# A change to a kernel

A Trainium2 kernel in raw Bass. Each change is traced through the code before it is run; then its result is given, and at the end why.

## The inputs

From the reference program:

~~~python
D_MODEL = 1024
BATCH = 1
SEQ = 512
DEPTH = 1
DEC_BATCH = 8
DEC_SEQ = 16
PAST_LEN = 1024
CHUNK = 64
EPS = 1e-6
SSM_EXPAND = 2
SSM_INNER = SSM_EXPAND * D_MODEL
SSM_HEADDIM = 64
SSM_HEADS = SSM_INNER // SSM_HEADDIM
SSM_GROUPS = 4
SSM_STATE = 128
CONV_WIDTH = 4
CONV_DIM = SSM_INNER + 2 * SSM_GROUPS * SSM_STATE
ATTN_HEADS = 16
ATTN_KV_HEADS = 2
HEAD_DIM = 64
ATTN_REP = ATTN_HEADS // ATTN_KV_HEADS
ATTN_WIDTH = ATTN_HEADS * HEAD_DIM
IDX_HEADS = 8
IDX_DIM = 64
IDX_SCALE = (IDX_HEADS * IDX_DIM) ** -0.5
TOPK_MAX = 256
Q_BLOCK = 128
MOE_GROUPS = 4
EXPERTS_PER_GROUP = 8
N_EXPERTS = MOE_GROUPS * EXPERTS_PER_GROUP
EXPERT_FF = 256
TOPK_IN_GROUP = 2
N_BRANCHES = 2
PROJ_SIZES = (SSM_INNER, CONV_DIM, SSM_HEADS,
              ATTN_WIDTH, ATTN_KV_HEADS * HEAD_DIM, ATTN_KV_HEADS * HEAD_DIM,
              IDX_HEADS * IDX_DIM, IDX_DIM, IDX_HEADS,
              N_BRANCHES * D_MODEL)
PROJ_WIDTH = 9064
~~~

The reference program's inputs, by name, type and shape:

~~~text
x_prompt: float32 [1, 512, 1024]
x_sample: float32 [8, 16, 1024]
cache_k: float32 [8, 1024, 2, 64]
cache_v: float32 [8, 1024, 2, 64]
cache_kidx: float32 [8, 1024, 64]
state_conv: float32 [8, 3, 3072]
state_ssm: float32 [8, 32, 64, 128]
norm_mix_g: float32 [1024]
w_in: float32 [1024, 9064]
conv_w: float32 [4, 3072]
conv_b: float32 [3072]
dt_bias: float32 [32]
A_log: float32 [32]
D_skip: float32 [32]
ssm_norm_g: float32 [2048]
w_ssm_out: float32 [2048, 1024]
w_attn_out: float32 [1024, 1024]
w_o: float32 [1024, 1024]
norm_moe_g: float32 [1024]
w_router_group: float32 [1024, 4]
b_router_group: float32 [4]
w_router_expert: float32 [1024, 32]
b_router_expert: float32 [32]
w1: float32 [32, 1024, 256]
w3: float32 [32, 1024, 256]
w2: float32 [32, 256, 1024]
norm_final_g: float32 [1024]
~~~

## The kernel

This version passes the check below. Parts that the changes do not touch are left out, as marked.

~~~python
from contextlib import ExitStack
import concourse.bass as bass
from concourse import mybir
F32 = mybir.dt.float32
I32 = mybir.dt.int32
ALU = mybir.AluOpType
ACT = mybir.ActivationFunctionType
AX = mybir.AxisListType
P = 128
D = 1024
KD = D // P
TP = 512
SB, SQ = 8, 16
T = TP + SB * SQ
TH = T // 2
NT = T // P
SMP = NT - 1
PAST = 1024
KEYS = PAST + SQ
SP = SB // 2
KJ = PAST // P
# ... lines 22 to 27 left out
AH, AKV, HD = 16, 2, 64
AR = AH // AKV
# ... lines 30 to 37 left out
PAIRS = SMP * AR
ATT_SCALE = HD ** -0.5
MG, ME = 4, 8
NE = MG * ME
FF = 256
SLOTS = 64
TAIL = (2 * T - 1) // SLOTS
# ... lines 45 to 62 left out
SK, SV, SKI, SWI, SDT, SW = 0, 128, 256, 320, 328, 360
# ... lines 64 to 69 left out
        self.job, self.turn = {}, {}
        self.full, self.free = [0] * 8, [0] * 8
        self.last = [None] * 8
    def add(self, key, pool, readers=1, width=1):
        assert key not in self.job, key
        i = self.turn.get(pool, 0)
        self.turn[pool] = i + 1
        b = pool[i % len(pool)]
        before = sorted({self.last[c] for c in range(b, b + width) if self.last[c]})
        self.full[b] += 1
        self.free[b] += readers
        for c in range(b, b + width):
            self.last[c] = (b, self.free[b])
        self.job[key] = (b, self.full[b], before, self.free[b])
# ... lines 84 to 86 left out
    def add(self, key, used, parts):
        s = len(self.order) % self.slots
        self.loads[s] += 16 * len(parts)
        self.job[key] = (s, self.loads[s])
        self.order.append((key, used, parts))
def plan_banks():
# ... lines 93 to 96 left out
    for tt in range(NT + 1):
# ... lines 98 to 128 left out
    for c in range(2):
        for t in range(2 if c == 0 else 4, 4 * c + 4):
            b.add(("q", t), (2, 3, 4, 5, 6, 7))
# ... lines 132 to 145 stand in the diff
                b.add(("ds", s, g), (0, 3), width=3)
        if s + 1 < SB:
# ... lines 148 to 159 left out
                    b.add((what, n, c, h), any8)
    six = (0, 1, 2, 3, 4, 5)
# ... lines 162 to 178 stand in the diff
    return b
def plan_group(b, g):
    lo, hi = (0, 1, 2, 3), (4, 5, 6, 7)
# ... lines 182 to 189 left out
        for tt in range(NT):
# ... lines 191 to 230 left out
    if g == GROUPS - 1:
        b.add(("yt", g), lo)
# ... lines 233 to 244 stand in the diff
                 w_router_expert, b_router_expert, w1, w3, w2, norm_final_g,
                 y_prompt, y_sample, k_prompt, v_prompt, kidx_prompt, conv_prompt, ssm_prompt,
# ... lines 247 to 250 left out
    def cols(a, n, at=0):
# ... lines 252 to 281 left out
    with ExitStack() as ctx:
        def sb(name, shape, dtype=F32):
            return ctx.enter_context(nc.sbuf_tensor(name, shape, dtype))
        def sem(name):
            return ctx.enter_context(nc.semaphore(name))
# ... lines 287 to 294 left out
        adm_idx, adm_att = sb("adm_idx", [P, P]), sb("adm_att", [P, P])
# ... lines 296 to 318 left out
        ssq = sb("ssq", [P, 6, 8])
        wring = sb("wring", [P, 3, KD, 512])
        hT = sb("hT", [P, KD, T])
        kvtm = sb("kvtm", [P, NT, SW])
        oT = sb("oT", [P, KD, T])
        hTf = hT[:].rearrange("p k t -> p (k t)")
        oTf = oT[:].rearrange("p k t -> p (k t)")
        arena = sb("arena", [P, 27030])
        class Arena:
            def __init__(self, base, at=0):
                self.base, self.at = base, at
            def take(self, *shape):
                n = 1
                for s in shape:
                    n *= s
                v = self.base[:, self.at:self.at + n]
                self.at += n
                assert self.at <= self.base.shape[1], self.at
                if len(shape) == 1:
                    return v
                names = "abcd"[:len(shape)]
                return v.rearrange(f"p ({' '.join(names)}) -> p {' '.join(names)}",
                                   **{names[i]: shape[i] for i in range(len(shape))})
        keep = Arena(arena)
        kT, qs = keep.take(T), keep.take(SB, KD, SQ)
        bias_p = [None] + [keep.take(P * (i + 1)) for i in range(1, 4)]
# ... lines 345 to 381 left out
        a3 = Arena(arena, kept)
        ptN, vnew = a3.take(2, P), a3.take(SB, P)
        assert a3.at <= a2_xs
        a3.at = a2_xs
        a3.take(8, T)
        bexp = a3.take(2, KEYS)
# ... lines 388 to 396 stand in the diff
        assert a4.at <= a2_xs
        a4.at = a2_xs
# ... lines 399 to 406 stand in the diff
        gm, tops, gexp = a5.take(NT), a5.take(NT, 8), a5.take(NT, MG)
        pick, own, best1, prod = a5.take(NE), a5.take(NE), a5.take(1), a5.take(2, NE)
        rs1 = a5.take(3, NT)
        hot = a5.take(2, NT, NE)
        cnt, csum = a5.take(NT, NE), a5.take(NT, NE)
        tmp_e, tabs = a5.take(2 * NT * NE), a5.take(3, NE)
        need, first_x, scan = a5.take(NE), a5.take(NE), a5.take(2, NE)
        rk, xk, qk, bk = (a5.take(2, NT) for _ in range(4))
        fills = a5.take((T - 1) // SLOTS)
        wr = a5.take(KD, MG + NE)
# ... lines 417 to 428 stand in the diff
        y_rows = nc.dram_tensor("y_rows", (4 * T, HD2), F32, kind="Internal").ap()
        x_full, y_full = (a.rearrange("(t h) d -> t (h d)", h=2) for a in (x_rows, y_rows))
        q_spill = nc.dram_tensor("q_spill", (P, KD, TP), F32, kind="Internal").ap()
        a_rows = nc.dram_tensor("a_rows", (NT, HEADS, P), F32, kind="Internal").ap()
        y_spill = nc.dram_tensor("y_spill", (P, 16, T), F32, kind="Internal").ap()
        full = [sem(f"full{i}") for i in range(8)]
        free = [sem(f"free{i}") for i in range(8)]
        slot_loaded = [sem(f"slot_loaded{i}") for i in range(3)]
        params_loaded, rows_loaded = sem("params_loaded"), sem("rows_loaded")
        tile_loaded = [sem(f"tile_loaded{i}") for i in range(NT)]
        consts, out_written = sem("consts"), sem("out_written")
        dve_chain, pool_chain = sem("dve_chain"), sem("pool_chain")
        def bank(key, width=1):
            b = banks.job[key][0]
            return psum[:, b * 512:(b + width) * 512]
        def pbank(i):
            return psum[:, i * 512:(i + 1) * 512]
        def claim(pe, key):
            for b, n in banks.job[key][2]:
                pe.wait_ge(free[b], n)
            return bank(key)
        def filled(ins, key):
            ins.then_inc(full[banks.job[key][0]], 1)
        def wait_full(eng, key):
            b, n, _, _ = banks.job[key]
            eng.wait_ge(full[b], n)
        def release(ins, key):
            ins.then_inc(free[banks.job[key][0]], 1)
        def wait_read(eng, key, short=0):
            b, _, _, n = banks.job[key]
            eng.wait_ge(free[b], n - short)
# ... lines 460 to 465 left out
        S = {name: sem(name) for name in (
            "ident_ready", "zeroed", "z_ready", "row_squares", "row_var", "row_std", "x_scaled",
            "a_row_ready", "wl_ready", "wsel_ready", "rel_used",
            "bias_ready", "dt_exp", "a_exp", "a_ready", "raw_ready", "conv_done",
# ... lines 470 to 476 stand in the diff
        st0_loaded = [sem(f"st0_loaded{i}") for i in range(4)]
        st0_written = [sem(f"st0_written{i}") for i in range(4)]
        decays_loaded = [sem(f"decays_loaded{i}") for i in range(3)]
        w2_loaded = [sem(f"w2_loaded{i}") for i in range(XS)]
        gathered_rows = [sem(f"gathered_rows{i}") for i in range(RS)]
        scattered = [sem(f"scattered{i}") for i in range(RS)]
        pair = {name: [sem(f"{name}{i}") for i in range(2)] for name in (
            "kx_loaded", "kb_loaded", "bexp_loaded", "vb_loaded", "xres_loaded", "cin_loaded")}
        def final_sp(sp, r):
            for tt in range(NT):
                for c in range(2):
                    sp.dma_start(ypart[:, tt, c, :], y_full[c * T + tt * P:c * T + (tt + 1) * P, :]) \
                        .then_inc(tile_loaded[tt], 16)
            for tt in range(NT):
                sp.wait_ge(S["fin_ready"], r * NT + tt + 1)
                dst = y_prompt[0, tt * P:(tt + 1) * P, :] if tt < SMP else y_sample.rearrange("b q d -> (b q) d")
                sp.dma_start(dst, sums[:, tt, :]).then_inc(S["y_written"], 16)
            sp.wait_ge(S["y_written"], 16 * NT * (r + 1))
        FINAL = ((0, 2), (2, 4), (4, 5))
        def final_act(act, r):
# ... lines 497 to 503 stand in the diff
        final_links = [0]
        def final_dve(dve, r):
            stt, tt_, ts_ = nc.vector.scalar_tensor_tensor, nc.vector.tensor_tensor, nc.vector.tensor_scalar
            def link(ins):
                final_links[0] += 1
                ins.then_inc(S["last_chain"], 1)
                dve.wait_ge(S["last_chain"], final_links[0])
            def scaled(i):
                a, b = FINAL[i]
                v, q, t = ssq[:, 4, a:b], ssq[:, 5, a:b], ssq[:, 2, a:b]
                dve.wait_ge(S["row_std"], 2 * NT + len(FINAL) * r + i + 1)
                link(nc.vector.reciprocal(q, q))
                link(tt_(t, q, q, ALU.mult))
                link(tt_(t, t, v, ALU.mult))
                link(ts_(t, t, -0.5, 1.5, ALU.mult, ALU.add))
                link(tt_(q, q, t, ALU.mult))
                for tt in range(a, b):
                    stt(out=sums[:, tt, :], in0=sums[:, tt, :], scalar=ssq[:, 5, tt:tt + 1], in1=fin_row, op0=ALU.mult,
                        op1=ALU.mult).then_inc(S["fin_ready"], 1)
            dve.wait_ge(S["fin_loaded"], 16)
            for i in range(len(FINAL) + 1):
                if i < len(FINAL):
                    for tt in range(*FINAL[i]):
                        dve.wait_ge(tile_loaded[tt], 16 + 32 * (r + 1))
                        link(stt(out=sums[:, tt, :], in0=ypart[:, tt, 0, :], scalar=wk[:, 0, tt:tt + 1],
                                 in1=x1[:, tt, :], op0=ALU.mult, op1=ALU.add))
                        stt(out=sums[:, tt, :], in0=ypart[:, tt, 1, :], scalar=wk[:, 1, tt:tt + 1],
                            in1=sums[:, tt, :], op0=ALU.mult, op1=ALU.add).then_inc(S["parts_added"], 1)
                if i > 0:
                    scaled(i - 1)
                if i < len(FINAL):
                    a, b = FINAL[i]
                    dve.wait_ge(S["row_squares"], 2 * NT + r * NT + b)
                    ts_(ssq[:, 4, a:b], ssq[:, 4, a:b], 1.0 / D, EPS, ALU.mult, ALU.add).then_inc(S["row_var"], 1)
# ... lines 538 to 542 left out
        def _(sp):
# ... lines 544 to 553 left out
            def load_decays(g, tt):
# ... lines 555 to 561 left out
                at = (tt % 3) * 1024
# ... lines 563 to 640 left out
            for s in range(SB + 1):
                if s < SB:
# ... lines 643 to 648 left out
                    for t in range(AR):
                        at = 32 * (s % 4) + SQ * (s // 4)
                        sp.dma_start(bexp[t * SQ:(t + 1) * SQ, s % 2, :], bias_s[at:at + SQ, :]) \
                            .then_inc(pair["bexp_loaded"][s % 2], 16)
                if s >= 1:
# ... lines 654 to 656 left out
                    sp.dma_start(vb[:, b % 2, :, :], cache_v[b].rearrange("(j p) g d -> p j (g d)", p=P)) \
                        .then_inc(pair["vb_loaded"][b % 2], 16)
# ... lines 659 to 661 left out
            def load13(e):
                for c, w in enumerate((w1, w3)):
                    sp.dma_start(w13[e % XS][:, c].rearrange("p k f -> p (k f)"),
                                 w[e].rearrange("(p k) f -> p (k f)", k=KD)).then_inc(w13_loaded[e % XS], 16)
            def load2(e):
                sp.dma_start(w2s[e % XS], w2[e].rearrange("(k p) n -> p k n", p=P)).then_inc(w2_loaded[e % XS], 16)
            sp.wait_ge(S["m_ready"], 8)
            wait_full(sp, ("b", 1, 3, 1))
# ... lines 670 to 692 stand in the diff
            for e in range(XS, NE):
                sp.wait_ge(S["up_full"], e - XS + 1)
                load13(e)
                sp.wait_ge(S["dn_full"], e - XS + 1)
                load2(e)
# ... lines 698 to 706 left out
        def _(pool):
            n = [0]
            def link(ins):
                n[0] += 1
                ins.then_inc(pool_chain, 1)
                pool.wait_ge(pool_chain, n[0])
# ... lines 713 to 758 left out
            for g in range(GROUPS):
# ... lines 760 to 792 left out
                for u in range(2):
                    src, dst = (v.rearrange("p (r u q) -> p u r q", u=2, q=SQ)[:, u, :, :]
# ... lines 795 to 824 left out
            for i in range(4):
                pool.wait_ge(st0_written[i], 16 * ST0_USES[i])
# ... lines 827 to 837 stand in the diff
                pool.indirect_dma_start(rows_in[:, e % RS, :], None, x_rows[:, :],
                                        bass.IndirectOffsetOnAxis(ap=src_row[:, e:e + 1], axis=0),
                                        bounds_check=2 * T - 1, oob_is_err=False) \
                    .then_inc(gathered_rows[e % RS], 16)
            for e in range(RS):
                gather(e)
            pool.wait_ge(S["y_filled"], 64)
            pool.wait_ge(S["rows_ready"], 2)
            for e in range(NE):
# ... lines 847 to 849 left out
                pool.wait_ge(S["dn_read"], e + 1)
# ... lines 851 to 856 left out
        def ssd_pe(pe, g, product, turn, prompt, sample, halves):
            mm = nc.tensor.matmul
# ... lines 859 to 963 left out
            def new_states(half):
                outs = [claim(pe, ("sn", g, half, r)) for r in range(4)]
                for i in range(2):
                    j = 2 * half + i
                    for r in range(4):
                        rows = slice(32 * r, 32 * (r + 1))
# ... lines 970 to 1001 left out
            if g == GROUPS - 1:
                sample_rows_pe(pe, g, turn)
                w = wait_chunk(pe, ("wga", 0))
                for j in range(4):
# ... lines 1006 to 1018 stand in the diff
            for j in range(4):
                ins = turn(o[:, j * P:(j + 1) * P], ytmp[:, j * P:(j + 1) * P])
            filled(ins, ("yt", g))
        def squares_pe(pe, g):
            mm = nc.tensor.matmul
            pe.wait_ge(S["squares_added"], g + 1)
            for i, (a, b) in enumerate(((0, TP), (TP, T))):
                o = claim(pe, ("ss", g, i))
                filled(mm(o[:, 0:b - a], ones[:], ssrow[:, a:b], start=True, stop=True), ("ss", g, i))
# ... lines 1028 to 1065 stand in the diff
                    wait_read(pe, ("kc", s, 1))
                    for g in range(AKV):
                        claim(pe, ("ds", s, g))
                    for c in range(3):
                        for g in range(AKV):
                            rows = slice(HD * g, HD * (g + 1))
                            o = bank(("ds", s, g), 3)[:, 0:KEYS]
                            lo, hi = c * 512, min((c + 1) * 512, KEYS)
# ... lines 1074 to 1077 left out
                if s + 1 < SB:
                    pe.wait_ge(pair["kb_loaded"][(s + 1) % 2], 16 * ((s + 1) // 2 + 1))
# ... lines 1080 to 1117 left out
        def _(pe):
            mm = nc.tensor.matmul
# ... lines 1120 to 1123 left out
            def turn(out, in_, rows=P):
                return nc.tensor.transpose(out, in_, ident[0:rows, 0:rows])
# ... lines 1126 to 1182 left out
            for i in range(1, 4):
                for h in range(IH):
# ... lines 1185 to 1187 left out
                    rows = slice(HD * (h % 2), HD * (h % 2) + HD)
# ... lines 1189 to 1198 left out
            for b in range(SB):
                rows = slice(HD * (b % 2), HD * (b % 2) + HD)
# ... lines 1201 to 1274 left out
            def x1_half(t, n):
                o = claim(pe, ("x1", t, n))
                for k in range(KD):
                    if t == 0 and n == 0 and k >= 4:
                        pe.wait_ge(S["m_ready"], k + 1)
                    ins = mm(o, mrg[:, k, t * P:(t + 1) * P], ws[n][:, k, :], start=k == 0, stop=k == KD - 1)
                filled(ins, ("x1", t, n))
            def rows_turned(t, c):
                wait_read(pe, ("x1", t, c))
                o = claim(pe, ("h2", t, c))
                for k in range(4):
                    ins = turn(o[:, k * P:(k + 1) * P], x1[:, t, (4 * c + k) * P:(4 * c + k + 1) * P])
                filled(ins, ("h2", t, c))
            def router(t):
                if t == 0:
                    pe.wait_ge(S["router_loaded"], 32)
                o = claim(pe, ("rt", t))
# ... lines 1292 to 1298 stand in the diff
                o = claim(pe, ("rank", t))
                ins = mm(o[:, 0:NE], cum_p[:], cnt[:, t, :], start=True, stop=t == 0)
                if t > 0:
                    ins = mm(o[:, 0:NE], ones[:], csum[:, t - 1, :], start=False, stop=True)
                filled(ins, ("rank", t))
            def placed(t):
                pe.wait_ge(S["at_ready"], 2 * t + 2)
                if t == 0:
                    claim(pe, ("slots",))
                for c in range(2):
                    ins = mm(bank(("slots",))[:, 0:NE], at_pos[:, t % 2, c].rearrange("p h q -> p (h q)"),
                             at_blk[:, t % 2, c, :], start=t == 0 and c == 0, stop=t == NT - 1 and c == 1)
                    if t == NT - 1 and c == 0:
                        ins.then_inc(S["at_used"], 1)
                if t < NT - 1:
                    ins.then_inc(S["at_used"], 1)
                else:
                    filled(ins, ("slots",))
            def spill_placed(i):
                pe.wait_ge(S["at_ready"], 2 * NT + i + 1)
# ... lines 1319 to 1323 left out
                if i < 2 * NT - 1:
                    ins.then_inc(S["at_used"], 1)
                else:
                    filled(ins, ("spill",))
# ... lines 1328 to 1345 stand in the diff
            filled(mm(o[:, 0:NE], ones[:], csum[:, NT - 1, :], start=True, stop=True), ("tot",))
            for b in range(6):
                pe.wait_ge(free[b], banks.free[b])
            def turned(e):
                pe.wait_ge(gathered_rows[e % RS], 16 * (e // RS + 1))
# ... lines 1351 to 1395 left out
        def ssd_act(act, g, fn, copy):
# ... lines 1397 to 1399 left out
            for j in range(7):
# ... lines 1401 to 1433 left out
                if j > 0:
# ... lines 1435 to 1439 left out
                    fn(dst[:, TP:T].rearrange("p (b q) -> p b q", q=SQ),
                       acc[:, 0, 512:664].rearrange("p (b q) -> p b q", q=19)[:, :, 3:19], ACT.Silu,
                       bias=cb_col[:, ct:ct + 1]).then_inc(S["xs_ready"], 1)
# ... lines 1443 to 1495 left out
        def decays_act(act, g, tt, fn):
# ... lines 1497 to 1499 left out
            if tt:
# ... lines 1501 to 1504 left out
                for i in range(2):
                    dst = ebs[:, tt % 2, 2 * i * P:2 * (i + 1) * P].rearrange("p (j l) -> p j l", l=P)
                    src = decays(tt, i).rearrange("p (j o l) -> p o j l", o=2, l=P)
                    if tt == SMP:
                        dst = dec[:, 2 * i:2 * i + 2, :]
                        src = decays(tt, i).rearrange("p (j o b q) -> p o j b q", o=2, b=SB, q=SQ)[:, :, :, :, SQ - 1]
# ... lines 1511 to 1532 left out
        def _(act):
            fn = nc.scalar.activation
            def copy(key, out, in_):
                wait_full(act, key)
                release(fn(out, in_, ACT.Copy), key)
# ... lines 1538 to 1591 left out
            fn(w2v, w2v, ACT.Exp, scale=-1.0).then_inc(S["a_exp"], 1)
            for c in range(2):
                for t in range(2 if c == 0 else 4, 4 * c + 4):
                    copy(("q", t), oT[:, t, 0:TP], bank(("q", t)))
                wait_full(act, ("qS", c))
                for t in range(4):
                    ins = fn(qs[:, :, 4 * c + t, :],
                             bank(("qS", c))[:, t * P:(t + 1) * P].rearrange("p (b q) -> p b q", q=SQ), ACT.Copy)
# ... lines 1600 to 1621 stand in the diff
            def probs_turned(b, g, c):
                copy(("pt", b, g, c), ptS[:, g, 4 * c:4 * c + 4, :],
                     bank(("pt", b, g, c)).rearrange("p (j q) -> p j q", j=4))
            def exponent(s, g):
                u = AKV * s + g
                v = AH * SMP + u
                wait_read(act, ("ds", s, g))
                fn(pexp[:, u % 4, :], pexp[:, u % 4, :], ACT.Exp, bias=mx[:, v % 8:v % 8 + 1], scale=-1.0,
                   accum_out=rsum[:, v % 8:v % 8 + 1]).then_inc(S["at_exp"], 1)
# ... lines 1631 to 1647 left out
            act.wait_ge(S["ss_var"], 1)
            fn(rt, rt, ACT.Sqrt).then_inc(S["ss_std"], 1)
            for what in ("ga", "gb"):
                wait_read(act, (what[1], 0, 3, 1))
                act.wait_ge(S["m_ready"], 4)
# ... lines 1653 to 1663 stand in the diff
                    u = e + 1
                    act.wait_ge(S["up_full"], u + 1)
                    fn(hsil[:, u % 2], pbank(2 + u % 2)[:, 0:HF], ACT.Silu).then_inc(S["silu_ready"], 1)
                    act.wait_ge(S["heT_full"], u + 1)
                    fn(heT[:, u % 2].rearrange("p h q -> p (h q)"), pbank(2 + u % 2)[:, FF:FF + P], ACT.Copy) \
                        .then_inc(S["heT_ready"], 1)
                if e >= 0:
                    act.wait_ge(S["dn_full"], e + 1)
                    if e >= RS:
                        act.wait_ge(scattered[e % RS], 16 * (e // RS))
                    fn(ysl[:, e % RS, :], pbank(4 + e % 2), ACT.Copy).then_inc(S["dn_read"], 1)
                if e == 16:
                    act.wait_ge(S["r_exp_in"], 2)
# ... lines 1677 to 1803 left out
        def squares_dve(dve, g):
            tt_ = nc.vector.tensor_tensor
            for i, (a, b) in enumerate(((0, TP), (TP, T))):
                wait_full(dve, ("ss", g, i))
                src = bank(("ss", g, i))[:, 0:b - a]
                release(nc.vector.tensor_copy(ssrow[:, a:b], src), ("ss", g, i))
                wait_read(dve, ("ss", g, i))
        def attention_dve(dve, link, over):
            tt_, ts_, copy = nc.vector.tensor_tensor, nc.vector.tensor_scalar, nc.vector.tensor_copy
            def least(key, out, scores, bias, u):
                release(nc.vector.tensor_tensor_reduce(out=out, in0=scores, in1=bias, scale=-ATT_SCALE, scalar=3.0e38,
                                                       op0=ALU.add, op1=ALU.min, accum_out=mx[:, u % 8:u % 8 + 1]), key)
            def scaled(p, u):
                dve.wait_ge(S["at_exp"], u + 1)
# ... lines 1818 to 1837 stand in the diff
                        u = AKV * s + g
                        wait_full(dve, ("ds", s, g))
                        if g == 0:
                            dve.wait_ge(pair["bexp_loaded"][s % 2], 16 * AR * (s // 2 + 1))
# ... lines 1842 to 1886 left out
        def place_dve(dve, t, link):
            tt_, ts_ = nc.vector.tensor_tensor, nc.vector.tensor_scalar
            wait_full(dve, ("rank", t))
            rank = bank(("rank", t))[:, 0:NE].rearrange("p (o e) -> p o e", o=1).broadcast_to([P, 2, NE])
            release(tt_(prod, hot[:, :, t, :], rank, ALU.mult), ("rank", t))
            wait_read(dve, ("rank", t))
            link(nc.vector.tensor_reduce(rk[:, :, t], prod, AX.X, ALU.add))
            for c in range(2):
                ts_(at_pos[:, t % 2, c], count2[:], rk[:, c, t:t + 1], -1.0, ALU.subtract, ALU.is_equal) \
                    .then_inc(S["at_ready"], 1)
        def rows_dve(dve, key, lo, hi, link):
# ... lines 1898 to 1900 left out
            nowhere, second, at = (tabs[:, i, 0:hi - lo] for i in range(3))
# ... lines 1902 to 1932 left out
        def spill_scan_dve(dve, link):
            tt_, copy = nc.vector.tensor_tensor, nc.vector.tensor_copy
# ... lines 1935 to 1941 left out
        def spill_blocks_dve(dve, part, over, link):
# ... lines 1943 to 1945 left out
            if part == 0:
                rows = first_x.rearrange("p (o e) -> p o e", o=1).broadcast_to([P, 2 * NT, NE])
# ... lines 1948 to 1977 left out
        def _(dve):
# ... lines 1979 to 1982 left out
            def link(ins):
                n[0] += 1
                ins.then_inc(dve_chain, 1)
                dve.wait_ge(dve_chain, n[0])
# ... lines 1987 to 2040 left out
            for b in range(SB):
                at = SQ * (b // 4)
# ... lines 2043 to 2046 left out
            def top(a, b):
                for k in range(a, min(b, ROUNDS)):
                    i = min(k // ROUNDS_P, 3)
                    scores = bias_p[i + 1] if i < 3 else bias_s
# ... lines 2051 to 2085 left out
            nc.vector.tensor_copy(rt, rr).then_inc(S["ss_var"], 1)
# ... lines 2087 to 2116 left out
            for m in range(2):
                for branch in (branch_b, branch_a) if m == 0 else (branch_a, branch_b):
                    branch(m)
            def residual(t, m):
                if m == 0:
# ... lines 2122 to 2138 stand in the diff
                link(tt_(tmp_, r, r, ALU.mult))
                link(tt_(tmp_, tmp_, var, ALU.mult))
                link(ts_(tmp_, tmp_, -0.5, 1.5, ALU.mult, ALU.add))
                tt_(r, r, tmp_, ALU.mult).then_inc(S["scale_ready"], 1)
                dve.wait_ge(S["scale_ready"], t + 1)
# ... lines 2144 to 2157 stand in the diff
                if e + 2 < NE:
                    u = e + 2
# ... lines 2160 to 2164 left out
                if 0 <= e + 1 < NE:
                    u = e + 1
                    dve.wait_ge(S["silu_ready"], u + 1)
                    tt_(hetm[:, u % 2], pbank(2 + u % 2)[:, HF:FF], hsil[:, u % 2], ALU.mult).then_inc(S["he_ready"], 1)
# ... lines 2169 to 2300 left out
~~~

## The check

Each version is built for the chip and then run in the instruction-level simulator with its race detector on. The run must end, and the outputs must be finite and agree with the reference within bounds. A version can fail by a data race, a semaphore race, a deadlock, NaN or inf, wrong values, a read of memory that it has not written, or a refusal by the build. The simulator fills memory that was never written with NaN and refuses most reads of bytes that still belong to an earlier tile.

## Change 1, to the kernel above

~~~diff
--- before.py
+++ after.py
@@ -132,14 +132,17 @@
         b.add(("qS", c), (2, 3, 4, 5, 6, 7))
     for g in range(GROUPS):
         plan_group(b, g)
-    for n in range(PAIRS + 3):
-        if n < PAIRS:
-            for g in range(AKV):
-                b.add(("s", n, g), (0, 1, 2, 3))
-        if n >= 3 and (n - 3) % 4 == 0:
-            b.add(("o", (n - 3) // 4), (6, 7))
-        if 2 <= n < PAIRS + 2:
-            b.add(("pT", n - 2), (4,), width=2)
+    for d in range(PAIRS // 2 + 2):
+        for a in range(2):
+            if d < PAIRS // 2:
+                for g in range(AKV):
+                    b.add(("s", 2 * d + a, g), (0, 1, 2, 3))
+        if d >= 2 and d % 2 == 0:
+            b.add(("o", (d - 2) // 2), (7,))
+        for a in range(2):
+            if 1 <= d < PAIRS // 2 + 1:
+                for g in range(AKV):
+                    b.add(("pT", 2 * d - 2 + a, g), (4, 5, 6))
     for s in range(-1, SB + 1):
         if 0 <= s < SB:
             for g in range(AKV):
@@ -162,17 +165,20 @@
     for tt in range(NT + 1):
         if tt < NT:
             b.add(("x1", tt, 0), six)
-        if tt > 0:
+        if 0 < tt < NT:
             b.add(("h2", tt - 1, 1), six)
-        if tt > 1:
+        if 1 < tt < NT:
             b.add(("rank", tt - 2), six)
         if tt < NT:
             b.add(("x1", tt, 1), six)
             b.add(("h2", tt, 0), six)
+        if tt == NT - 1:
+            b.add(("h2", tt, 1), six)
         if tt > 0:
             b.add(("rt", tt - 1), six)
         if tt == 2:
             b.add(("slots",), (7,))
+    b.add(("rank", NT - 2), six)
     b.add(("rank", NT - 1), six)
     b.add(("tot",), (6,))
     b.add(("spill",), (7,))
@@ -233,12 +239,11 @@
         for c in range(4):
             for h in range(2):
                 b.add(("ga", 0, c, h), lo)
-            if c == 3:
-                for i in range(2):
-                    b.add(("ss", g, i), hi)
         for c in range(4):
             for h in range(2):
                 b.add(("gb", 0, c, h), lo)
+        for i in range(2):
+            b.add(("ss", g, i), hi)
 def hybrid_layer(nc, x_prompt, x_sample, cache_k, cache_v, cache_kidx, state_conv, state_ssm,
                  norm_mix_g, w_in, conv_w, conv_b, dt_bias, A_log, D_skip, ssm_norm_g,
                  w_ssm_out, w_attn_out, w_o, norm_moe_g, w_router_group, b_router_group,
@@ -388,9 +393,9 @@
         mx, rsum, rinv = a3.take(8), a3.take(8), a3.take(8)
         kb, vb, kcT = a3.take(2, KJ, P), a3.take(2, KJ, P), a3.take(2, PAST)
         ptS = a3.take(2, KJ, P)
-        a3p = Arena(arena, a3.at)
+        a3p = Arena(arena, a3.at - 2 * KJ * P)
         pexp = a3.take(4, KEYS)
-        sm, pT = a3p.take(6, 512), a3p.take(2, 512)
+        sm, pT = a3p.take(8, 512), a3p.take(2, 2, 512)
         a4 = Arena(arena, 0)
         mrg = a4.take(KD, T)
         rr, rt = a4.take(T), a4.take(T)
@@ -399,8 +404,8 @@
         gate = a4.take(2, 4, T)
         yz = a4.take(16, T)
         a5 = Arena(arena, KD * T)
-        xres, x1 = a5.take(2, D), a5.take(NT, D)
-        h2T, xn = a5.take(KD, T), oTf.rearrange("p (t d) -> p t d", t=NT)
+        w2_first, x1 = a5.take(2 * D), a5.take(NT, D)
+        h2T, xn = a5.take(2, KD, P), a5.take(3, D)
         rows_in, hgT, ysl = a5.take(RS, HD2), a5.take(2, KD, SLOTS), a5.take(RS, HD2)
         hsil, hetm, heT = a5.take(2, HF), a5.take(2, HF), a5.take(2, 2, SLOTS)
         lg = a5.take(NT, MG + NE)
@@ -417,12 +422,13 @@
         at_pos, at_blk = a5.take(2, 2, 2, SLOTS), a5.take(2, 2, NE)
         wringf = wring.rearrange("p s k n -> p s (k n)")
         w13 = [v.rearrange("p (c k f) -> p c k f", c=2, k=KD) for v in
-               (hTf[:, 0:2 * KD * FF], wringf[:, 1], wringf[:, 2], wringf[:, 0], oTf[:, 0:2 * KD * FF])]
-        h2f = h2T.rearrange("p k t -> p (k t)")
+               (hTf[:, 0:2 * KD * FF], wringf[:, 1], oTf[:, 0:2 * KD * FF], wringf[:, 2], wringf[:, 0])]
         w2s = [v.rearrange("p (k n) -> p k n", k=2) for v in
-               (arena[:, 0:2 * D], arena[:, 2 * D:4 * D], arena[:, 4 * D:6 * D], h2f[:, 0:2 * D], h2f[:, 3 * D:5 * D])]
+               (w2_first, arena[:, 0:2 * D], arena[:, 2 * D:4 * D], xn.rearrange("p t d -> p (t d)")[:, 0:2 * D],
+                h2T.rearrange("p u k q -> p (u k q)"))]
+        squares_out = oTf.rearrange("p (t d) -> p t d", t=NT)
         nothing = ssq[:, 5, 7:8]
-        fin_row = h2f[:, 2 * D:3 * D]
+        fin_row = arena[:, 4 * D:5 * D]
         ypart = wring.rearrange("p s k n -> p (s k n)")[:, 0:2 * NT * D].rearrange("p (t c d) -> p t c d", t=NT, c=2)
         sums = hTf.rearrange("p (t d) -> p t d", t=NT)
         x_rows = nc.dram_tensor("x_rows", (2 * T, HD2), F32, kind="Internal").ap()
@@ -470,7 +476,7 @@
             "xs_ready", "gathered", "bms_ready", "state_new", "ys_done", "arow_written", "ebs_ready", "mt_size", "mt_exp", "xw_ready", "mt_ready",
             "y_gated", "y_squares", "y_gained", "squares_added",
             "q_spilled", "y_spilled", "crow_written", "sout_written", "q_back", "vnew_loaded", "y_back",
-            "router_loaded", "fin_loaded", "at_exp", "p_scaled", "ss_var", "ss_std", "m_ready", "scale_ready", "hx_scaled", "r_exp_in", "r_exp", "hot_ready", "rows_ready", "at_ready", "at_used",
+            "router_loaded", "fin_loaded", "at_exp", "rinv_ready", "p_scaled", "ss_var", "ss_std", "m_ready", "scale_ready", "hx_scaled", "r_exp_in", "r_exp", "hot_ready", "rows_ready", "at_ready", "at_used",
             "t_full", "t_read", "up_full", "silu_ready", "he_ready", "heT_full", "heT_ready",
             "dn_full", "dn_read", "xn_stored", "fin_ready", "y_filled", "y_written", "parts_added", "last_chain")}
         w13_loaded = [sem(f"w13_loaded{i}") for i in range(XS)]
@@ -497,7 +503,7 @@
             for a, b in FINAL:
                 for tt in range(a, b):
                     act.wait_ge(S["parts_added"], r * NT + tt + 1)
-                    nc.scalar.activation(xn[:, tt, :], sums[:, tt, :], ACT.Square, accum_out=ssq[:, 4, tt:tt + 1]) \
+                    nc.scalar.activation(squares_out[:, tt, :], sums[:, tt, :], ACT.Square, accum_out=ssq[:, 4, tt:tt + 1]) \
                         .then_inc(S["row_squares"], 1)
                 act.wait_ge(S["row_var"], 2 * NT + len(FINAL) * r + FINAL.index((a, b)) + 1)
                 nc.scalar.activation(ssq[:, 5, a:b], ssq[:, 4, a:b], ACT.Sqrt).then_inc(S["row_std"], 1)
@@ -670,23 +676,21 @@
             sp.dma_start(wr[:, :, 0:MG], w_router_group.rearrange("(k p) n -> p k n", p=P)).then_inc(S["router_loaded"], 16)
             sp.dma_start(wr[:, :, MG:], w_router_expert.rearrange("(k p) n -> p k n", p=P)).then_inc(S["router_loaded"], 16)
             for tt in range(NT):
-                if tt >= 2:
-                    wait_read(sp, ("x1", tt - 2, 1))
                 src = x_prompt[0, tt * P:(tt + 1) * P, :] if tt < SMP else x_sample.rearrange("b q d -> (b q) d")
-                sp.dma_start(xres[:, tt % 2, :], src).then_inc(pair["xres_loaded"][tt % 2], 16)
-                if tt == 1:
-                    load13(0)
-                    load13(1)
+                sp.dma_start(x1[:, tt, :], src).then_inc(pair["xres_loaded"][tt % 2], 16)
+            load13(0)
+            load2(0)
+            load13(1)
+            load13(2)
             wait_read(sp, ("x1", NT - 1, 1))
-            load2(0)
-            load13(2)
             load2(1)
             load13(3)
             load2(2)
+            load13(4)
             wait_full(sp, ("rt", NT - 1))
+            sp.wait_ge(S["xn_stored"], 16 * NT)
+            sp.wait_ge(gathered_rows[0], 16)
             load2(3)
-            sp.wait_ge(S["xn_stored"], 16 * NT)
-            load13(4)
             load2(4)
             sp.dma_start(fin_row, norm_final_g.rearrange("(o n) -> o n", o=1).broadcast_to([P, D])) \
                 .then_inc(S["fin_loaded"], 16)
@@ -827,11 +831,16 @@
             for s in range(SB):
                 pool.dma_start(vnew[0:SQ, s, :], kvtm[SQ * s:SQ * (s + 1), SMP, SV:SV + P]) \
                     .then_inc(S["vnew_loaded"], 16)
-            wait_read(pool, ("x1", NT - 1, 1))
-            link(nc.gpsimd.memset(rows_in, 0.0))
+            for u in range(AKV * PAIRS):
+                w = P * (u // AKV // AR + 1)
+                pool.wait_ge(S["rinv_ready"], u + 1)
+                nc.gpsimd.tensor_tensor(sm[:, u % 8, 0:w], sm[:, u % 8, 0:w],
+                                        rinv[:, u % 8:u % 8 + 1].broadcast_to([P, w]), ALU.mult).then_inc(S["p_scaled"], 1)
             for tt in range(NT):
                 pool.wait_ge(S["hx_scaled"], tt + 1)
-                pool.dma_start(x_full[tt * P:(tt + 1) * P, :], xn[:, tt, :]).then_inc(S["xn_stored"], 16)
+                pool.dma_start(x_full[tt * P:(tt + 1) * P, :], xn[:, tt % 3, :]).then_inc(S["xn_stored"], 16)
+                if tt == 0:
+                    link(nc.gpsimd.memset(rows_in, 0.0))
             pool.wait_ge(S["xn_stored"], 16 * NT)
             pool.wait_ge(S["rows_ready"], 1)
             def gather(e):
@@ -1006,13 +1015,12 @@
                     for h in range(2):
                         o = claim(pe, ("ga", 0, j, h))
                         filled(product(o[:, 0:TH], w, j * P, P, halves[h], TH), ("ga", 0, j, h))
-                    if j == 3:
-                        squares_pe(pe, g)
                 w = wait_chunk(pe, ("wgb", 0))
                 for j in range(4):
                     for h in range(2):
                         o = claim(pe, ("gb", 0, j, h))
                         filled(product(o[:, 0:TH], w, j * P, P, halves[h], TH), ("gb", 0, j, h))
+                squares_pe(pe, g)
         def sample_rows_pe(pe, g, turn):
             wait_read(pe, ("ys", g))
             o = claim(pe, ("yt", g))
@@ -1028,38 +1036,40 @@
         def attention_pe(pe, turn):
             mm = nc.tensor.matmul
             pe.wait_ge(S["q_back"], 16)
-            for n in range(PAIRS + 3):
-                if n < PAIRS:
-                    i, t = n // AR, n % AR
+            def scores(n):
+                i, t = n // AR, n % AR
+                for g in range(AKV):
+                    o = claim(pe, ("s", n, g))
+                    rows = slice(HD * g, HD * (g + 1))
+                    filled(mm(o[:, 0:P * (i + 1)], oT[rows, t, i * P:(i + 1) * P], kT[rows, 0:P * (i + 1)],
+                              start=True, stop=True), ("s", n, g))
+            def values(m):
+                i, t = m // AR, m % AR
+                if m % 4 == 0:
+                    claim(pe, ("o", m // 4))
+                oo = bank(("o", m // 4))
+                for g in range(AKV):
+                    wait_read(pe, ("pT", m, g))
+                for c in range(i + 1):
                     for g in range(AKV):
-                        o = claim(pe, ("s", n, g))
-                        rows = slice(HD * g, HD * (g + 1))
-                        filled(mm(o[:, 0:P * (i + 1)], oT[rows, t, i * P:(i + 1) * P], kT[rows, 0:P * (i + 1)],
-                                  start=True, stop=True), ("s", n, g))
-                if n >= 3:
-                    m = n - 3
-                    i, t = m // AR, m % AR
-                    if m % 4 == 0:
-                        oo = claim(pe, ("o", m // 4))
-                    wait_read(pe, ("pT", m))
-                    for c in range(i + 1):
-                        for g in range(AKV):
-                            ins = mm(oo[HD * g:HD * (g + 1), (t % 4) * P:(t % 4 + 1) * P],
-                                     kvtm[:, c, SV + g * HD:SV + (g + 1) * HD], pT[:, g, c * P:(c + 1) * P],
-                                     start=c == 0, stop=c == i)
-                    if m % 4 == 3:
-                        filled(ins, ("o", m // 4))
-                if 2 <= n < PAIRS + 2:
-                    m = n - 2
-                    for g in range(AKV):
-                        u = AKV * m + g
-                        pe.wait_ge(S["p_scaled"], u + 1)
-                        if g == 0:
-                            claim(pe, ("pT", m))
-                        o = bank(("pT", m), 2)[:, g * 512:(g + 1) * 512]
-                        for c in range(m // AR + 1):
-                            ins = turn(o[:, c * P:(c + 1) * P], sm[:, u % 6, c * P:(c + 1) * P])
-                    filled(ins, ("pT", m))
+                        ins = mm(oo[HD * g:HD * (g + 1), (t % 4) * P:(t % 4 + 1) * P],
+                                 kvtm[:, c, SV + g * HD:SV + (g + 1) * HD], pT[:, m % 2, g, c * P:(c + 1) * P],
+                                 start=c == 0, stop=c == i)
+                if m % 4 == 3:
+                    filled(ins, ("o", m // 4))
+            def probs_turned(m):
+                for g in range(AKV):
+                    u = AKV * m + g
+                    pe.wait_ge(S["p_scaled"], u + 1)
+                    o = claim(pe, ("pT", m, g))
+                    for c in range(m // AR + 1):
+                        ins = turn(o[:, c * P:(c + 1) * P], sm[:, u % 8, c * P:(c + 1) * P])
+                    filled(ins, ("pT", m, g))
+            for d in range(PAIRS // 2 + 2):
+                for stage, lag in ((scores, 0), (values, 2), (probs_turned, 1)):
+                    for m in (2 * (d - lag), 2 * (d - lag) + 1):
+                        if 0 <= m < PAIRS:
+                            stage(m)
             for s in range(-1, SB + 1):
                 if 0 <= s < SB:
                     wait_read(pe, ("kc", s, 0))
@@ -1292,7 +1302,7 @@
                 for k in range(KD):
                     if k % 4 == 0:
                         wait_read(pe, ("h2", t, k // 4))
-                    ins = mm(o[:, 0:MG + NE], h2T[:, k, t * P:(t + 1) * P], wr[:, k, :], start=k == 0, stop=k == KD - 1)
+                    ins = mm(o[:, 0:MG + NE], h2T[:, t % 2, k, :], wr[:, k, :], start=k == 0, stop=k == KD - 1)
                 filled(ins, ("rt", t))
             def ranked(t):
                 pe.wait_ge(S["hot_ready"], 2 * t + 1)
@@ -1328,18 +1338,22 @@
             for tt in range(NT + 1):
                 if tt < NT:
                     x1_half(tt, 0)
-                if tt > 0:
+                if 0 < tt < NT:
                     rows_turned(tt - 1, 1)
-                if tt > 1:
+                if 1 < tt < NT:
                     ranked(tt - 2)
                 if tt < NT:
                     x1_half(tt, 1)
                     rows_turned(tt, 0)
+                if tt == NT - 1:
+                    rows_turned(tt, 1)
                 if tt > 0:
                     router(tt - 1)
-                if tt > 1:
+                if 1 < tt < NT:
                     placed(tt - 2)
+            ranked(NT - 2)
             ranked(NT - 1)
+            placed(NT - 2)
             placed(NT - 1)
             o = claim(pe, ("tot",))
             pe.wait_ge(S["hot_ready"], 2 * NT)
@@ -1600,22 +1614,25 @@
                 release(ins, ("qS", c))
             for g in range(GROUPS):
                 ssd_act(act, g, fn, copy)
-            for n in range(PAIRS + 3):
-                if n < PAIRS:
-                    w = P * (n // AR + 1)
-                    for g in range(AKV):
-                        u = AKV * n + g
-                        wait_read(act, ("s", n, g))
-                        fn(sm[:, u % 6, 0:w], sm[:, u % 6, 0:w], ACT.Exp, bias=mx[:, u % 8:u % 8 + 1], scale=-1.0,
-                           accum_out=rsum[:, u % 8:u % 8 + 1]).then_inc(S["at_exp"], 1)
-                if n >= 3 and (n - 3) % 4 == 3:
-                    c = (n - 3) // 4
+            for d in range(PAIRS // 2 + 2):
+                for a in range(2):
+                    n = 2 * d + a
+                    if n < PAIRS:
+                        w = P * (n // AR + 1)
+                        for g in range(AKV):
+                            u = AKV * n + g
+                            wait_read(act, ("s", n, g))
+                            fn(sm[:, u % 8, 0:w], sm[:, u % 8, 0:w], ACT.Exp, bias=mx[:, u % 8:u % 8 + 1], scale=-1.0,
+                               accum_out=rsum[:, u % 8:u % 8 + 1]).then_inc(S["at_exp"], 1)
+                if d >= 3 and d % 2 == 1:
+                    c = (d - 3) // 2
                     copy(("o", c), oT[:, 4 * (c % 2):4 * (c % 2) + 4, (c // 2) * P:(c // 2 + 1) * P],
                          bank(("o", c)).rearrange("p (t q) -> p t q", t=4))
-                if 2 <= n < PAIRS + 2:
-                    m = n - 2
-                    w = P * (m // AR + 1)
-                    copy(("pT", m), pT[:, :, 0:w], bank(("pT", m), 2).rearrange("p (g w) -> p g w", g=AKV)[:, :, 0:w])
+                for a in range(2):
+                    m = 2 * d - 2 + a
+                    if 0 <= m < PAIRS:
+                        w = P * (m // AR + 1)
+                        copy(("pT", m, 0), pT[:, a, 0, 0:w], bank(("pT", m, 0))[:, 0:w])
             def keys_turned(s):
                 for c in range(2):
                     copy(("kc", s, c), kcT[:, s % 2, 512 * c:512 * (c + 1)], bank(("kc", s, c)))
@@ -1653,11 +1670,13 @@
                 gate_act(act, what, 1, fn)
             for tt in range(NT):
                 wait_read(act, ("x1", tt, 1))
-                fn(xn[:, tt, :], x1[:, tt, :], ACT.Square, accum_out=ssq[:, 2, tt:tt + 1]).then_inc(S["row_squares"], 1)
+                if tt >= 3:
+                    act.wait_ge(S["xn_stored"], 16 * (tt - 2))
+                fn(xn[:, tt % 3, :], x1[:, tt, :], ACT.Square, accum_out=ssq[:, 2, tt:tt + 1]).then_inc(S["row_squares"], 1)
                 act.wait_ge(S["row_var"], NT + tt + 1)
                 fn(ssq[:, 3, tt:tt + 1], ssq[:, 2, tt:tt + 1], ACT.Sqrt).then_inc(S["row_std"], 1)
                 act.wait_ge(S["scale_ready"], tt + 1)
-                fn(xn[:, tt, :].rearrange("p (k f) -> p k f", k=KD), x1[:, tt, :].rearrange("p (f k) -> p k f", k=KD),
+                fn(xn[:, tt % 3, :].rearrange("p (k f) -> p k f", k=KD), x1[:, tt, :].rearrange("p (f k) -> p k f", k=KD),
                    ACT.Copy, scale=ssq[:, 3, tt:tt + 1]).then_inc(S["hx_scaled"], 1)
             for e in range(-1, NE):
                 if e + 1 < NE:
@@ -1818,20 +1837,31 @@
                 r = rinv[:, u % 8:u % 8 + 1]
                 link(nc.vector.reciprocal(r, rsum[:, u % 8:u % 8 + 1]))
                 ts_(p, p, r, None, ALU.mult).then_inc(S["p_scaled"], 1)
-            for n in range(PAIRS + 1):
-                if n < PAIRS:
-                    i = n // AR
-                    w = P * (i + 1)
-                    bias = adm_att[:] if i == 0 else bias_p[i]
-                    for g in range(AKV):
-                        u = AKV * n + g
-                        wait_full(dve, ("s", n, g))
-                        least(("s", n, g), sm[:, u % 6, 0:w], bank(("s", n, g))[:, 0:w], bias, u)
-                if n >= 1:
-                    w = P * ((n - 1) // AR + 1)
-                    for g in range(AKV):
-                        u = AKV * (n - 1) + g
-                        scaled(sm[:, u % 6, 0:w], u)
+            for d in range(PAIRS // 2 + 1):
+                for n in (2 * d, 2 * d + 1):
+                    if n < PAIRS:
+                        i = n // AR
+                        w = P * (i + 1)
+                        bias = adm_att[:] if i == 0 else bias_p[i]
+                        for g in range(AKV):
+                            u = AKV * n + g
+                            wait_full(dve, ("s", n, g))
+                            least(("s", n, g), sm[:, u % 8, 0:w], bank(("s", n, g))[:, 0:w], bias, u)
+                for a in range(2):
+                    n, m = 2 * d + a, 2 * d - 2 + a
+                    if n < PAIRS:
+                        for g in range(AKV):
+                            u = AKV * n + g
+                            dve.wait_ge(S["at_exp"], u + 1)
+                            if u >= 8:
+                                dve.wait_ge(S["p_scaled"], u - 7)
+                            nc.vector.reciprocal(rinv[:, u % 8:u % 8 + 1], rsum[:, u % 8:u % 8 + 1]) \
+                                .then_inc(S["rinv_ready"], 1)
+                    if 0 <= m < PAIRS:
+                        w = P * (m // AR + 1)
+                        key = ("pT", m, 1)
+                        wait_full(dve, key)
+                        release(copy(pT[:, a, 1, 0:w], bank(key)[:, 0:w]), key)
             for s in range(SB + 1):
                 if s < SB:
                     for g in range(AKV):
@@ -2122,17 +2152,19 @@
                     dve.wait_ge(pair["xres_loaded"][t % 2], 16 * (t // 2 + 1))
                 wait_full(dve, ("x1", t, m))
                 release(tt_(x1[:, t, 512 * m:512 * m + 512], bank(("x1", t, m)),
-                            xres[:, t % 2, 512 * m:512 * m + 512], ALU.add), ("x1", t, m))
+                            x1[:, t, 512 * m:512 * m + 512], ALU.add), ("x1", t, m))
             def turned_rows(t, c):
                 key = ("h2", t, c)
                 wait_full(dve, key)
-                release(tt_(h2T[:, 4 * c:4 * c + 4, t * P:(t + 1) * P], bank(key).rearrange("p (k q) -> p k q", k=4),
+                if t >= 2:
+                    wait_full(dve, ("rt", t - 2))
+                release(tt_(h2T[:, t % 2, 4 * c:4 * c + 4, :], bank(key).rearrange("p (k q) -> p k q", k=4),
                             over(gmoe_t[:, 4 * c:4 * c + 4], P), ALU.mult), key)
             def scale(t):
                 var, r, tmp_ = (ssq[:, i, t:t + 1] for i in (2, 3, 4))
                 dve.wait_ge(S["row_squares"], NT + t + 1)
                 ts_(var, var, 1.0 / D, EPS, ALU.mult, ALU.add).then_inc(S["row_var"], 1)
-                if t > 0:
+                if 0 < t < NT - 1:
                     place_dve(dve, t - 1, link)
                 dve.wait_ge(S["row_std"], NT + t + 1)
                 link(nc.vector.reciprocal(r, r))
@@ -2144,14 +2176,18 @@
             for tt in range(NT + 1):
                 if tt < NT:
                     residual(tt, 0)
-                if tt > 0:
+                if 0 < tt < NT:
                     turned_rows(tt - 1, 1)
                     scale(tt - 1)
                 if tt < NT:
                     residual(tt, 1)
                     turned_rows(tt, 0)
+                if tt == NT - 1:
+                    turned_rows(tt, 1)
+                    scale(tt)
                 if tt > 0:
                     select_dve(dve, tt - 1, link)
+            place_dve(dve, NT - 2, link)
             place_dve(dve, NT - 1, link)
             rows_dve(dve, ("slots",), 0, NE, link)
             for e in range(-2, NE):
~~~

### Trace

**Step 1: hunks in order.**
- `plan_banks`, attention: pairs of rows per trip `d`. "s" on banks 0-3, "o" on bank 7, "pT" one bank per `g` on 4, 5, 6.
- `plan_banks`, router: h2, rank and rt reordered around `tt == NT - 1`; the last two ranks come after the loop.
- `plan_group`: "ss" of the last group moves behind "gb".
- Arena: `a3p` starts 2·KJ·P = 2048 words earlier; `sm` has 8 slots, `pT` 2×2×512.
- `a5`: `xres` is replaced by `w2_first`; `h2T` has two tiles; `xn` has three tiles in the arena.
- `w13`, `w2s` and `fin_row` change places.
- New semaphore `rinv_ready`; `final_act` writes `squares_out`.
- SP: residual inputs go straight into `x1`, with no waits between tiles; weight loads reordered.
- Pool: scales the probabilities; stores `xn[:, tt % 3]`; the memset of `rows_in` moves.
- PE: squares after gb; attention stages; router and rank order.
- ACT: attention by pairs; `xn` ring with an `xn_stored` wait.
- DVE: reciprocals and the g=1 copies of pT; residual in place; `turned_rows` waits on rt.

**Step 2: attention bank order.** PAIRS = 4·8 = 32, so `d` runs 0..17. PE issues scores 2d, 2d+1, then values 2d-4, 2d-3, then turns 2d-2, 2d-1. The plan adds s, o, pT in that order. "o" is added at d = 2, 4, ..., 16 (8 jobs), and `values` claims at m = 0, 4, ..., 28, the same trips. ACT copies o at d = 3, ..., 17. Counts match.

**Step 3: can pT block on three banks?** At d=1 the jobs (0,0), (0,1), (1,0) fill 3 banks, and (1,1) needs the bank of (0,0). ACT frees that after its exps of d=1, which need only DVE's `least` of d=1. DVE's reciprocals at d=1 have u=4..7 and no p_scaled wait. At d=2, u=8 waits p_scaled ≥ 1 and u=11 waits ≥ 4; Pool reached those from the rinv_ready of d=0. At d=16 DVE copies (30,1) and (31,1); PE's values at d=17 then proceed. No cycle here.

**Step 4: ring slots.** Is `sm[u % 8]` rewritten while PE still reads it? `least` at d writes u=4d..4d+3 over rows 2d-4, 2d-3. DVE passed `wait_full(dve, key)` for ("pT", 2d-3, 1) at d-1, and PE matmuls complete in program order. `rinv` is guarded by `dve.wait_ge(S["p_scaled"], u - 7)`. `rsum` of u-8 was read before the same pT fulls. `pT[a]` was last read by values one pair earlier; the new pT full follows those matmuls on PE, so both copying engines are ordered.

**Step 5: p_scaled has two producers.** Pool adds 1..64, then DVE's `scaled` continues for samples. DVE's wait for the full of ("pT", 31, 1) comes after PE's wait for p_scaled ≥ 64, so DVE increments only after Pool's last one.

**Step 6: a3p space.** `sm` 8·512 = 4096 and `pT` 2048 make 6144, against `ptS` 2048 plus `pexp` 4·1040 = 6208. The region fits. Sample writes to `pexp` wait for full ("ds", s, g), issued on PE after the last values; ACT's `ptS` writes wait for later PE turns too. What SSD kept in the `ptS` bytes is set by left-out lines.

**Step 7: Pool operands.** `tensor_tensor` takes SBUF `sm` and a broadcast `rinv` column, with no PSUM operand. GpSimd may do this. Each element is scaled on its own partition.

**Step 8: squares moved.** gb now precedes "ss" on PE, and gb uses `lo` while "ss" uses `hi`. The ga and gb readers are in left-out lines; the name `gate_act` points to ACT, which meets `ss_var` only after attention. The printed lines show no cycle.

**Step 9: a5 layout.** Old sizes before `rows_in`: 2048+5120+5120. New: 2048+5120+2048+3072. Both are 12288, so later offsets stand. `x1` is at words 7168..12288, over gate and the start of yz. SP first waits `m_ready` ≥ 8 and full ("b", 1, 3, 1), the end of the merge and of the branch products. `wr` was already loaded behind those waits.

**Step 10: weights.** `load13(2)` writes oT early, after the branch products. `load13(3)` and `load13(4)` take wring 2 and 0 after the last x1 read. `load2(1)` and `load2(2)` overwrite mrg after that same read. `load2(3)` overwrites xn slots 0, 1 after all five stores (xn_stored ≥ 80), and `load2(4)` overwrites h2T after full ("rt", 4). `fin_row` at 4096..5120 is clear of every `w2s` entry. Nothing overlaps.

**Step 11: residual loads.** SP's loop is now `sp.dma_start(x1[:, tt, :], src).then_inc(pair["xres_loaded"][tt % 2], 16)` for tt=0..4. The removed `wait_read(sp, ("x1", tt - 2, 1))` was the only wait between tile tt-2 and tile tt. Before, tile 2 was issued only after DVE had consumed tile 0, so one load at a time was outstanding on each semaphore. Now tiles 0, 2, 4 all count on `xres_loaded[0]` and tiles 1, 3 on `xres_loaded[1]`, back to back.

DVE still waits `dve.wait_ge(pair["xres_loaded"][t % 2], 16 * (t // 2 + 1))`: t=0 needs 16, t=2 needs 32, t=4 needs 48. Does 16 mean tile 0 landed? A DMA's 16 comes from engines that finish independently. Nine engines done with tile 0 and seven already done with tile 2 make 16 while parts of tile 0 are missing. The Trainium skill's DMA page states this very case: two DMAs in flight sharing one semaphore can pass the earlier wait early, and one issuing queue does not give FIFO completion.

Does another line order it? DVE also waits full ("x1", 0, 0), but PE's matmul reads mrg and ws, not x1, and SP's later waits follow all five starts. Nothing closes it. At t=1, `xres_loaded[1]` ≥ 16 has the same fault with tile 3. Only t=4 and t=3, the final totals, are sound.

**Step 12: a second place.** ACT's new `act.wait_ge(S["xn_stored"], 16 * (tt - 2))` needs 16 at tt=3. Pool starts stores 0, 1, 2 as hx_scaled reaches 1, 2, 3, with no wait between them on xn_stored. Store 0 can be unfinished while stores 1 and 2 supply the missing counts, and slot 0 is then overwritten. Same fault, met later.

**Step 13: router order.** DVE's `scale(t)` places t-1 for t=1..3, matching PE's ranked 0..2. Ranks 3 and 4 follow the loop on both sides. `turned_rows(t)` for t≥2 waits full ("rt", t-2), which PE issued one trip earlier. `x1` bank jobs keep plan order.

**Step 14: weighing.** Attention, arena and router close on printed lines, apart from the noted left-out ones. The `xres_loaded` waits can be met by increments of different DMAs, on any schedule in which SP issues its five loads; the `xn_stored` wait comes after. The unlanded data would also be a data race, but the ambiguous wait comes first. The forecast is a semaphore race at the residual's first wait on `xres_loaded`.

Verdict before the run: it fails with a semaphore race (chance of passing: 8 in 100).

### Result

The version failed with a semaphore race.

~~~text
SemaphoreRace: DVE (I-10919) waits for semaphore $237 xres_loaded0 >= 16, which can be met by SP (I-381) (incremented it to 16) and also by SP (I-385) (incremented it to 48): on hardware the wait may pass after either.
~~~

## Trying a fix

Step 11 found this fault. DVE I-10919 is `residual`'s tile 0 wait for 16 on `xres_loaded0`; SP I-381 and I-385, by the reported counts 16 and 48, are the loads of tiles 0 and 4. Each load needs its own semaphore. Step 12's stores need one per `xn` slot.

~~~diff
--- before.py
+++ after.py
@@ -479,5 +479,5 @@
             "router_loaded", "fin_loaded", "at_exp", "rinv_ready", "p_scaled", "ss_var", "ss_std", "m_ready", "scale_ready", "hx_scaled", "r_exp_in", "r_exp", "hot_ready", "rows_ready", "at_ready", "at_used",
             "t_full", "t_read", "up_full", "silu_ready", "he_ready", "heT_full", "heT_ready",
-            "dn_full", "dn_read", "xn_stored", "fin_ready", "y_filled", "y_written", "parts_added", "last_chain")}
+            "dn_full", "dn_read", "fin_ready", "y_filled", "y_written", "parts_added", "last_chain")}
         w13_loaded = [sem(f"w13_loaded{i}") for i in range(XS)]
         st0_loaded = [sem(f"st0_loaded{i}") for i in range(4)]
@@ -488,5 +488,6 @@
         scattered = [sem(f"scattered{i}") for i in range(RS)]
         pair = {name: [sem(f"{name}{i}") for i in range(2)] for name in (
-            "kx_loaded", "kb_loaded", "bexp_loaded", "vb_loaded", "xres_loaded", "cin_loaded")}
+            "kx_loaded", "kb_loaded", "bexp_loaded", "vb_loaded", "cin_loaded")}
+        xn_stored = [sem(f"xn_stored{i}") for i in range(3)]
         def final_sp(sp, r):
             for tt in range(NT):
@@ -531,5 +532,5 @@
                 if i < len(FINAL):
                     for tt in range(*FINAL[i]):
-                        dve.wait_ge(tile_loaded[tt], 16 + 32 * (r + 1))
+                        dve.wait_ge(tile_loaded[tt], 32 + 32 * (r + 1))
                         link(stt(out=sums[:, tt, :], in0=ypart[:, tt, 0, :], scalar=wk[:, 0, tt:tt + 1],
                                  in1=x1[:, tt, :], op0=ALU.mult, op1=ALU.add))
@@ -678,5 +679,5 @@
             for tt in range(NT):
                 src = x_prompt[0, tt * P:(tt + 1) * P, :] if tt < SMP else x_sample.rearrange("b q d -> (b q) d")
-                sp.dma_start(x1[:, tt, :], src).then_inc(pair["xres_loaded"][tt % 2], 16)
+                sp.dma_start(x1[:, tt, :], src).then_inc(tile_loaded[tt], 16)
             load13(0)
             load2(0)
@@ -689,5 +690,6 @@
             load13(4)
             wait_full(sp, ("rt", NT - 1))
-            sp.wait_ge(S["xn_stored"], 16 * NT)
+            for i in range(3):
+                sp.wait_ge(xn_stored[i], 16 * len(range(i, NT, 3)))
             sp.wait_ge(gathered_rows[0], 16)
             load2(3)
@@ -839,8 +841,9 @@
             for tt in range(NT):
                 pool.wait_ge(S["hx_scaled"], tt + 1)
-                pool.dma_start(x_full[tt * P:(tt + 1) * P, :], xn[:, tt % 3, :]).then_inc(S["xn_stored"], 16)
+                pool.dma_start(x_full[tt * P:(tt + 1) * P, :], xn[:, tt % 3, :]).then_inc(xn_stored[tt % 3], 16)
                 if tt == 0:
                     link(nc.gpsimd.memset(rows_in, 0.0))
-            pool.wait_ge(S["xn_stored"], 16 * NT)
+            for i in range(3):
+                pool.wait_ge(xn_stored[i], 16 * len(range(i, NT, 3)))
             pool.wait_ge(S["rows_ready"], 1)
             def gather(e):
@@ -1672,5 +1675,5 @@
                 wait_read(act, ("x1", tt, 1))
                 if tt >= 3:
-                    act.wait_ge(S["xn_stored"], 16 * (tt - 2))
+                    act.wait_ge(xn_stored[tt % 3], 16 * (tt // 3))
                 fn(xn[:, tt % 3, :], x1[:, tt, :], ACT.Square, accum_out=ssq[:, 2, tt:tt + 1]).then_inc(S["row_squares"], 1)
                 act.wait_ge(S["row_var"], NT + tt + 1)
@@ -2150,5 +2153,5 @@
             def residual(t, m):
                 if m == 0:
-                    dve.wait_ge(pair["xres_loaded"][t % 2], 16 * (t // 2 + 1))
+                    dve.wait_ge(tile_loaded[t], 32)
                 wait_full(dve, ("x1", t, m))
                 release(tt_(x1[:, t, 512 * m:512 * m + 512], bank(("x1", t, m)),
~~~

Each residual load counts alone on `tile_loaded[tt]`, from 16 to 32, and the final waits rise by 16. A slot's second store needs `hx_scaled` after ACT's wait for its first. SP and Pool await slot totals 32, 32 and 16. The number of semaphores is unchanged. The risks are a left-out use of a removed name, a left-out count on `tile_loaded`, and a hidden fault in attention or the arena. The printed lines favour a pass. Chance of passing: 80 in 100.

The patched version passed the check.

The run confirms the patch as a whole under the check (it was not run on a chip). It cures the fault: each residual load and each `xn` slot now has its own count. All five loads and three slots still overlap, so nothing of the change is given up. The `xn_stored` half was not tested alone. The forecast's risks about left-out uses of the removed names and counts on `tile_loaded` did not show.

## Why change 1 failed

The message shows the broken rule. An increment that a wait for at least a count did not count, but that can meet it in place of one that it counted, must be ordered after the wait, or after the increments that the wait counted. The load of tile 4 is ordered after neither. The Trainium skill's DMA page gives the reason, since the engines of a DMA finish independently. Before the change, `wait_read(sp, ("x1", tt - 2, 1))` kept one load at a time outstanding on each semaphore. That page reports stale reads on trn2 from this, so the values on a chip could be wrong too (not run).

The trace in hindsight. The forecast before the first run was right, and step 11 decided it.

Step 12's second fault is real by the same rule, though the message does not report it: at tt=3 the 16 on `xn_stored` could come from stores 0, 1 and 2. The patched version counts on `xn_stored[tt % 3]` and waits on that slot.

Step 9's "over gate and the start of yz" rests on the unprinted `a2_xs`, and steps 6, 8 and 10 also lean on left-out lines. The pass of the patched version, whose patch changes only semaphores and waits, settles those doubts for the check only.

To carry over. When a change removes a wait between DMA starts, or adds a wait on a semaphore that several starts share, count how many of those DMAs can be in flight on it. A wait below the total that they bring the semaphore to may be met by the wrong DMA, unless each start that it does not count is ordered after the wait or after the increments that it counts.
